# A change to a kernel

A Trainium2 kernel in raw Bass. Each change is traced through the code before it is run; then its result is given, and at the end why.

## The inputs

From the reference program:

~~~python
D_MODEL = 1024
BATCH = 1
SEQ = 1024
DEPTH = 1
MIX_W = D_MODEL
M_HEADS = 4
M_HEAD_DIM = MIX_W // (2 * M_HEADS)
M_W = M_HEADS * M_HEAD_DIM
M_CHUNK = 128
CONV_K = 5
N_GATE = 4 * M_HEADS
A_HEADS = 4
A_V_DIM = (MIX_W - M_W) // A_HEADS
A_NOPE = A_V_DIM
A_ROPE = A_NOPE // 2
A_W = A_HEADS * A_V_DIM
Q_LORA = 3 * D_MODEL // 8
KV_LORA = D_MODEL // 4
ROPE_BASE = 10000.0
Q_BLOCK = 128
N_GROUPS = 4
EXP_PER_GROUP = 8
N_EXPERTS = N_GROUPS * EXP_PER_GROUP
TOP_K = 2
D_EXPERT = D_MODEL // 2
MOE_BLOCK = 128
POS_OFFSET_MAX = 1024
LN_EPS = 1e-5
RMS_EPS = 1e-6
IN_SIZES = (M_W, M_W, M_W, M_W, N_GATE, Q_LORA, KV_LORA, A_ROPE)
N_IN = 4 * M_W + N_GATE + Q_LORA + KV_LORA + A_ROPE
kernel_name = 'hymba_mlstm_mla_hmoe_deepnorm_encoder'
_drawn_inputs = setup_inputs
def setup_inputs(seed: int = 0) -> dict:
    key = jax.random.key(seed)
    ks = iter(jax.random.split(key, 48))
    f32 = jnp.float32
    L, D = DEPTH, D_MODEL
    beta = (8.0 * DEPTH) ** -0.25
    def nrm(shape, scale):
        return scale * jax.random.normal(next(ks), shape, f32)
    x = nrm((BATCH, SEQ, D), 1.0)
    c = nrm((BATCH, D), 1.0)
    positions = (jnp.arange(SEQ, dtype=jnp.int32)[None, :]
                 + jax.random.randint(next(ks), (BATCH, 1), 0, POS_OFFSET_MAX, dtype=jnp.int32))
    fb = jnp.linspace(3.0, 6.0, M_HEADS, dtype=f32)
    zb = jnp.zeros((M_HEADS,), f32)
    gate_base = jnp.stack([zb, fb, zb, fb])
    return {
        'x': x,
        'c': c,
        'positions': positions,
        'w_ada': nrm((L, D, 6 * D), 0.5 * D ** -0.5),
        'b_ada': nrm((L, 6 * D), 0.02),
        'w_in': nrm((L, D, N_IN), D ** -0.5),
        'conv_w': nrm((L, CONV_K, 2 * M_W), CONV_K ** -0.5),
        'conv_b': nrm((L, 2 * M_W), 0.02),
        'gate_b': gate_base[None] + nrm((L, 4, M_HEADS), 0.1),
        'mh_norm_g': 1.0 + nrm((L, M_W), 0.02),
        'q_norm_g': 1.0 + nrm((L, Q_LORA), 0.02),
        'kv_norm_g': 1.0 + nrm((L, KV_LORA), 0.02),
        'w_uq': nrm((L, Q_LORA, A_HEADS * (A_NOPE + A_ROPE)), Q_LORA ** -0.5),
        'w_ukv': nrm((L, KV_LORA, A_HEADS * (A_NOPE + A_V_DIM)), KV_LORA ** -0.5),
        'attn_norm_g': 1.0 + nrm((L, A_W), 0.02),
        'w_out': nrm((L, MIX_W, D), beta * MIX_W ** -0.5),
        'ln1_g': 1.0 + nrm((L, D), 0.02),
        'ln1_b': nrm((L, D), 0.02),
        'w_rg': nrm((L, D, N_GROUPS), D ** -0.5),
        'b_rg': nrm((L, N_GROUPS), 0.01),
        'w_re': nrm((L, D, N_EXPERTS), D ** -0.5),
        'b_re': nrm((L, N_EXPERTS), 0.01),
        'w_gate': nrm((L, N_EXPERTS, D, D_EXPERT), D ** -0.5),
        'w_up': nrm((L, N_EXPERTS, D, D_EXPERT), D ** -0.5),
        'w_down': nrm((L, N_EXPERTS, D_EXPERT, D), beta * D_EXPERT ** -0.5),
        'ln2_g': 1.0 + nrm((L, D), 0.02),
        'ln2_b': nrm((L, D), 0.02),
    }
def setup_inputs(seed=0):
    import zlib
    import numpy as np
    out = dict(_drawn_inputs(seed))
    spreads = {}
    factors = {'conv_b': 8.0,
     'mh_norm_g': 22.0,
     'q_norm_g': 8.0,
     'kv_norm_g': 4.097,
     'attn_norm_g': 14.253,
     'b_rg': 8.0,
     'b_re': 5.828,
     'ln2_g': 7.73,
     'ln2_b': 7.83}
    for name, (base, spread) in spreads.items():
        noise = np.random.default_rng([zlib.crc32(name.encode()), seed]).standard_normal(out[name].shape)
        drawn = base * np.exp(spread * noise) if base else spread * noise
        out[name] = jnp.asarray(drawn.astype(out[name].dtype))
    for name, factor in factors.items():
        out[name] = (out[name] * factor).astype(out[name].dtype)
    return out
~~~

## The kernel

This version passes the check below. Parts that the changes do not touch are left out, as marked.

~~~python
from contextlib import ExitStack, contextmanager
import numpy as np
import concourse.bass as bass
from concourse import mybir
F32 = mybir.dt.float32
I32 = mybir.dt.int32
ALU = mybir.AluOpType
ACT = mybir.ActivationFunctionType
AX = mybir.AxisListType.X
P = 128
D = 1024
T = 1024
TT = T // P
KD = D // P
H = 4
HD = 128
# ... lines 17 to 24 left out
QSCALE = HD ** -0.5
# ... lines 26 to 69 left out
        self.eng, self.sem, self.n, self.off = eng, sem, 0, 0
# ... lines 71 to 90 left out
class Kernel:
# ... lines 92 to 98 left out
    def sem(self, name):
        self.live.append(self.nc.alloc_semaphore(name=name))
        return self.live[-1]
    def clear_semaphores(self, kept=()):
        self.nc.clear_and_free_semaphores([s for s in self.live if not any(s is k for k in kept)])
        self.nc.all_engine_barrier()
        self.live = list(kept)
# ... lines 106 to 112 left out
    def build(self):
        nc = self.nc
        with self.ctx:
            self.ps = self.ctx.enter_context(nc.psum_tensor("ps", [P, 8, 512], F32))
# ... lines 117 to 120 left out
            with ExitStack() as mix:
# ... lines 122 to 143 left out
                self.clear_semaphores(kept=[*self.s_gg, self.s_wkv])
# ... lines 145 to 158 left out
    def project_tokens(self):
        nc, ps, cst, mod = self.nc, self.ps, self.cst, self.mod
# ... lines 161 to 182 left out
        with ExitStack() as x, nc.Block() as block:
# ... lines 184 to 291 left out
            def _(act):
# ... lines 293 to 298 left out
                def partial(i):
# ... lines 300 to 303 left out
                    nc.scalar.copy(part[:, i % 2, 0:n], ps[:, 7, 0:n]).then_inc(s_part, 1)
# ... lines 305 to 307 left out
                def turned(t):
                    act.wait_ge(s_tr, t + 1)
                    nc.scalar.copy(self.uT[:, 0:4, t * P:(t + 1) * P], ps[:, 2 * t, :].rearrange("p (k t) -> p k t", k=4)).then_inc(s_ua, 1)
# ... lines 311 to 319 left out
                def latents(t):
                    act.wait_ge(s_g[3], t + 1)
                    nc.scalar.copy(self.ckv[:, t, :], ps[:, 5, 0:256])
                    nc.scalar.copy(self.kr[:, t, :], ps[:, 5, 256:320]).then_inc(s_e[3], 1)
                def first_latents(t):
                    at = first_at[t][3][1]
                    nc.scalar.copy(self.ckv[:, t, CKV2:KVL], ps[:, 5, at:at + KVL - CKV2])
                    nc.scalar.copy(self.kr[:, t, :], ps[:, 5, at + KVL - CKV2:at + 208]).then_inc(s_e[3], 1)
# ... lines 328 to 432 left out
    def project_channels(self, up):
        nc, ps = self.nc, self.ps
# ... lines 435 to 466 left out
        with ExitStack() as x, nc.Block() as block:
# ... lines 468 to 497 left out
            def _(sp):
# ... lines 499 to 528 left out
                with nc.allow_non_contiguous_dma("one sum to a chunk"):
# ... lines 530 to 595 left out
            def _(act):
# ... lines 597 to 608 left out
                for c in range(7):
# ... lines 610 to 613 left out
                    a.copy(raw[:, j, 2:T + 2], ps[:, 2 * j:2 * j + 2, :].rearrange("p a b -> p (a b)")).then_inc(s_raw[j], 1)
# ... lines 615 to 620 left out
                a.copy(raw[:, 1, 2:T // 2 + 2], ps[:, 2, :]).then_inc(s_lraw, 1)
# ... lines 622 to 627 left out
                a.copy(raw[:, 1, T // 2 + 2:T + 2], ps[:, 3, :]).then_inc(s_lraw, 1)
# ... lines 629 to 675 left out
                def convolved(c):
                    j = c % 2
                    dve.wait_ge(s_raw[j], c // 2 + 1)
                    if c > 1:
                        dve.wait_ge(s_act[j], c // 2)
                    ch.link(v.tensor_scalar(acc[:, j], raw[:, j, 0:T], cw[:, c, 0:1], cw[:, c, 5:6], ALU.mult, ALU.add))
                    for tap in range(1, 5):
                        op = v.scalar_tensor_tensor(out=acc[:, j], in0=raw[:, j, tap:tap + T], scalar=cw[:, c, tap:tap + 1],
                                                    in1=acc[:, j], op0=ALU.mult, op1=ALU.add)
                        if tap < 4:
                            ch.link(op)
                    op.then_inc(s_cv[j], 1)
                    dve.wait_ge(s_cv[j], c // 2 + 1)
                def convolved_last():
                    dve.wait_ge(s_act[1], 3)
                    for n, (t0, t1) in enumerate(SPLIT):
                        dve.wait_ge(s_lraw, n + 1)
                        part = acc[:, 1, t0:t1]
                        ch.link(v.tensor_scalar(part, raw[:, 1, t0:t1], cw[:, 7, 0:1], cw[:, 7, 5:6], ALU.mult, ALU.add))
                        for tap in range(1, 5):
                            op = v.scalar_tensor_tensor(out=part, in0=raw[:, 1, t0 + tap:t1 + tap], scalar=cw[:, 7, tap:tap + 1], in1=part,
                                                        op0=ALU.mult, op1=ALU.add)
                            if tap < 4:
                                ch.link(op)
                        op.then_inc(s_lcv, 1)
                        dve.wait_ge(s_lcv, n + 1)
                def columns():
                    dve.wait_ge(s_b, 1)
                    ch.link(v.tensor_copy(flat(bcol[:]), ps[:, 4, 0:64]))
                    ch.link(v.tensor_tensor(flat(self.acol[:]), flat(g2[:, 0]), flat(bcol[:]), ALU.subtract))
                    v.tensor_copy(ahc[:], self.acol[:].rearrange("p d c h -> p d h c")).then_inc(s_a, 1)
                def turned():
                    dve.wait_ge(s_at, 1)
                    v.tensor_copy(aT[:, 0:P], ps[0:64, 5, 0:P]).then_inc(s_atc, 1)
                    v.tensor_copy(aT[:, P:P + 1], ps[0:64, 5, P:P + 1]).then_inc(s_atc, 1)
                def maxima():
                    dve.wait_ge(s_rows, 48)
                    st = step[:].rearrange("h d c t -> h d (c t)")
                    v.tensor_tensor_scan(rows[:, 0, :], st[:, 0, :], rows[:, 0, :], 0.0, ALU.add, ALU.max).then_inc(s_M, 1)
                    v.tensor_tensor_scan(rows[:, 1, :][:, ::-1], st[:, 1, :][:, ::-1], rows[:, 1, :][:, ::-1], 0.0, ALU.add, ALU.max).then_inc(s_M, 1)
                def m_columns():
                    dve.wait_ge(s_mc, 1)
                    ch.link(v.tensor_copy(mcol[:, 1], ps[:, 6, 0:64].rearrange("p (d h c) -> p d c h", d=2, h=H)))
                    v.tensor_tensor(flat(mcol[:, 0]), flat(mcol[:, 1]), flat(bcol[:]), ALU.add).then_inc(s_mb, 1)
                def factors():
                    dve.wait_ge(s_mb2, 1)
                    ch.link(v.tensor_copy(mend[:].rearrange("p d q c h -> p (d q c h)"), ps[:, 7, 0:128]))
                    ch.link(v.memset(self.mext[:], 0.0))
                    ch.link(v.tensor_copy(self.mext[:, 0, 2:TT + 1, :], mend[:, 0, 0, 0:TT - 1, :]))
                    ch.link(v.tensor_copy(self.mext[:, 1, 1:TT, :], mend[:, 1, 0, 1:TT, :]))
                    for d in range(2):
                        ch.link(v.tensor_tensor(self.wg[:, d], self.acol[:, d], mend[:, d, 1], ALU.subtract))
                        op = v.tensor_tensor(self.dec[:, d], self.mext[:, d, 1:TT + 1, :], mend[:, d, 1], ALU.subtract)
                        if d == 0:
                            ch.link(op)
                    op.then_inc(s_f, 1)
                dve.wait_ge(s_cw, 96)
                convolved(0)
                columns()
                convolved(1)
                turned()
                convolved(2)
                convolved(3)
                maxima()
                convolved(4)
                convolved(5)
                m_columns()
                convolved(6)
                factors()
                convolved_last()
    def late_part(self, pool, ch, n, w):
        g = self.nc.gpsimd
        pool.wait_ge(self.s_lw[LATE_HOME[n]], 16 * LATE_HOME[:n + 1].count(LATE_HOME[n]))
        ch.link(g.tensor_tensor(w, w, self.ca[:].unsqueeze(2).to_broadcast([P, KD, PC]), ALU.mult))
        ch.link(g.tensor_tensor(w[:, 0:4, :], w[:, 0:4, :], w[:, 4:8, :], ALU.add))
        ch.link(g.tensor_tensor(w[:, 0:2, :], w[:, 0:2, :], w[:, 2:4, :], ALU.add))
        g.tensor_tensor(self.late_parts[:, n % AHEAD, :], w[:, 0, :], w[:, 1, :], ALU.add).then_inc(self.s_lpart, 1)
    def mlstm(self, up):
        nc, ps = self.nc, self.ps
        N = ("mm", "w", "a", "sc", "kt", "p", "kw", "q", "o", "cm", "h", "cn")
# ... lines 756 to 761 stand in the diff
        s_lpart = self.s_lpart
        w_ada = self.i["w_ada"].rearrange("(p k) n -> p k n", k=KD)
        self.hdir = self.uT[:].rearrange("p (d a) (c n) -> p d (a c) n", d=2, c=2)
        self.s_gg, self.s_wkv = [self.sem(f"lat_g_loaded{j}") for j in range(2)], self.sem("w_ukv_loaded")
        self.wkv = self.mod[:, 0:2, :]
        with ExitStack() as x, nc.Block() as block:
            sb = lambda n, s: self.sb(n, s, ctx=x)
            mb1, w, ab, p, q, kw = (sb(n, [P, 2, H, P]) for n in ("m_spread_odd", "W", "ab", "pT", "qs", "kw"))
            mb = [self.mb0, mb1]
            cst8 = sb("Caug", [P, 2, H, HD + 1])
            den = sb("den", [P, 2, H])
            hn = HD + 1
            w_late = [self.w_late0, sb("w_ada_late", [P, KD, PC])[:]]
            late_rows = [self.mod[:, 2, :], self.mod[:, 3, :], self.mod[:, 4, :], self.gate2[:]]
            late = lambda n: late_rows[n // 4][:, n % 4 * PC:(n % 4 + 1) * PC]
            HALVES = [(i, d) for i in range(TT) for d in range(2)]
            chunk = lambda i, d: i if d == 0 else TT - 1 - i
            cols = lambda i, d: slice(chunk(i, d) * P, (chunk(i, d) + 1) * P)
            @block.sync
            def _(sp):
                def modulation(n):
                    if n > AHEAD + 1:
                        sp.wait_ge(s_lpart, n - 1)
                    at = EARLY * 512 + n * PC
                    sp.dma_start(w_late[LATE_HOME[n]], w_ada[:, :, at:at + PC]).then_inc(s_lw[LATE_HOME[n]], 16)
                def maxima(i, d):
                    if i > 1:
                        sp.wait_ge(S["mm"][d], i - 1)
                        sp.wait_ge(S["a"][d], i - 1)
                    sp.dma_start(mb[i % 2][:, d], self.md[d][:, cols(i, d)].partition_broadcast(P)).then_inc(s_mb[d][i % 2], 16)
                def bias(r):
                    at = EARLY * 512 + r * D
                    sp.dma_start(late_rows[r], self.i["b_ada"][at:at + D].partition_broadcast(P)).then_inc(s_lb[r], 16)
                maxima(*HALVES[2])
                maxima(*HALVES[3])
                bias(0)
                modulation(AHEAD + 1)
                maxima(*HALVES[4])
                maxima(*HALVES[5])
                for k in range(len(HALVES) - 2):
                    if k + 6 < len(HALVES):
                        maxima(*HALVES[k + 6])
                    if k % 2 == 0 and 2 <= k <= 12:
                        modulation(AHEAD + 1 + k // 2)
                    if k % 4 == 1 and k // 4 < 3:
                        bias(k // 4 + 1)
                with nc.allow_non_contiguous_dma("gains with a channel to a partition"):
                    sp.dma_start(self.lat_g[:, 0:QL // P], self.i["q_norm_g"].rearrange("(k p) -> p k", p=P)).then_inc(self.s_gg[0], 16)
                    sp.dma_start(self.lat_g[:, QL // P:], self.i["kv_norm_g"].rearrange("(k p) -> p k", p=P)).then_inc(self.s_gg[1], 16)
                sp.wait_ge(s_lpart, len(HALVES) - 1)
                sp.dma_start(self.wkv, self.i["w_ukv"].rearrange("(k p) n -> p k n", p=P)).then_inc(self.s_wkv, 16)
            @block.gpsimd
            def _(pool):
                ch = Chain(pool, s_lsum)
                for n in range(AHEAD, len(HALVES)):
                    pool.wait_ge(s_ls, n - AHEAD + 1)
                    self.late_part(pool, ch, n, w_late[LATE_HOME[n]])
            @block.scalar
            def _(act):
                a = nc.scalar
                def decays(i, d):
                    c = chunk(i, d)
                    act.wait_ge(s_mb[d][i % 2], 16 * (i // 2 + 1))
                    if i > 0:
                        act.wait_ge(S["q"][d], i)
                    for h in range(H):
                        op = a.activation(ab[:, d, h, :], mb[i % 2][:, d, h, :], ACT.Exp, bias=self.mext[:, d, c + 1, h:h + 1], scale=-1.0)
                    op.then_inc(S["a"][d], 1)
                    act.wait_ge(S["mm"][d], i + 1)
                    for h in range(H):
                        op = a.activation(w[:, d, h, :], w[:, d, h, :], ACT.Exp, bias=self.acol[:, d, c, h:h + 1], scale=-1.0)
                    op.then_inc(S["w"][d], 1)
                def keys(i, d):
                    if i == TT - 1:
                        return
                    act.wait_ge(S["kt"][d], i + 1)
                    if i > 0:
                        act.wait_ge(S["cm"][d], i)
# ... lines 840 to 861 stand in the diff
                def key_turns(i, d):
                    if i == TT - 1:
                        return
                    if d == 1:
                        pe.wait_ge(S["kw"][0], i + 1)
                    elif i > 0:
                        pe.wait_ge(S["kw"][1], i)
                    for h in range(H):
                        m = t.transpose(ps[:, 2, h * P:(h + 1) * P], self.qkT[:, 4 + h, cols(i, d)], self.c(C_ID))
                    m.then_inc(S["kt"][d], 1)
                def outer(i, d):
                    c = chunk(i, d)
                    pe.wait_ge(S["p"][d], i + 1)
                    pe.wait_ge(S["q"][d], i + 1)
                    if i > 0:
                        pe.wait_ge(S["cn"][d], i)
                    if d == 1:
                        pe.wait_ge(S["h"][0], i + 1)
                    elif i > 0:
                        pe.wait_ge(S["h"][1], i)
                    for h in range(H):
                        o = ps[:, 3 + h // 2, (h % 2) * hn:(h % 2 + 1) * hn]
                        t.matmul(o, p[:, d, h, :], self.vaug[:, c, h, :], start=True, stop=False)
                        m = t.matmul(o, q[:, d, h, :], cst8[:, d, h, :], start=False, stop=True)
                    m.then_inc(S["o"][d], 1)
                def memory(i, d):
                    c = chunk(i, d)
                    if i == TT - 1:
                        return
                    pe.wait_ge(S["kw"][d], i + 1)
                    if d == 1:
                        pe.wait_ge(S["cn"][0], i + 1)
                    elif i > 0:
                        pe.wait_ge(S["cn"][1], i)
                    for h in range(H):
                        m = t.matmul(ps[:, 5 + h // 2, (h % 2) * hn:(h % 2 + 1) * hn], kw[:, d, h, :], self.vaug[:, c, h, :], start=True, stop=True)
                    m.then_inc(S["cm"][d], 1)
                def spread(n):
                    pe.wait_ge(s_lpart, n + 1)
                    if n > 0:
                        pe.wait_ge(s_late, n)
                    t.matmul(ps[:, 7, PC:2 * PC], self.c(C_ONE), self.late_parts[:, n % AHEAD, :], start=True, stop=True).then_inc(s_ls, 1)
                scores(0, 0)
                key_turns(0, 0)
                scores(0, 1)
                key_turns(0, 1)
                pe.wait_ge(s_c0, 1)
                for k, (i, d) in enumerate(HALVES):
                    outer(i, d)
                    memory(i, d)
                    if k + 2 < len(HALVES):
                        scores(*HALVES[k + 2])
                        key_turns(*HALVES[k + 2])
                    spread(k)
                self.keep_clocked(2, 3)
            @block.vector
            def _(dve):
                v = nc.vector
                ch = Chain(dve, s_v)
                po = ps[:, 3:5, 0:2 * hn].rearrange("p b (h e) -> p b h e", h=2)
                def masked(i, d):
                    dve.wait_ge(s_mb[d][i % 2], 16 * (i // 2 + 1))
                    if i > 0:
# ... lines 925 to 935 stand in the diff
                                           op0=ALU.mult, op1=ALU.mult).then_inc(S["q"][d], 1)
                def rows(i, d):
                    c = chunk(i, d)
                    dve.wait_ge(S["o"][d], i + 1)
                    den4 = den[:, d].rearrange("p (b h a) -> p b h a", b=2, a=1)
                    em4 = self.emm[:, d, c:c + 1, :].rearrange("p a (b h) -> p b h a", b=2)
                    ch.link(v.scalar_tensor_tensor(out=den4, in0=po[:, :, :, HD:hn], scalar=-1.0, in1=em4, op0=ALU.mult, op1=ALU.max))
                    ch.link(v.tensor_tensor(den4, den4, po[:, :, :, HD:hn], ALU.max))
                    ch.link(v.reciprocal(den[:, d], den[:, d]))
                    v.tensor_tensor(self.hdir[:, d, c:c + 1, :].rearrange("p a (b h e) -> p (a b) h e", b=2, h=2),
                                    po[:, :, :, 0:HD], den4.to_broadcast([P, 2, 2, HD]), ALU.mult).then_inc(S["h"][d], 1)
                def state(i, d):
                    if i == TT - 1:
                        return
                    dve.wait_ge(S["cm"][d], i + 1)
                    if i > 0:
                        dve.wait_ge(S["cn"][d], i)
                    for h in range(H):
                        op = v.scalar_tensor_tensor(out=cst8[:, d, h, :], in0=cst8[:, d, h, :], scalar=self.dec[:, d, chunk(i, d), h:h + 1],
                                                    in1=ps[:, 5 + h // 2, (h % 2) * hn:(h % 2 + 1) * hn], op0=ALU.mult, op1=ALU.add)
                    op.then_inc(S["cn"][d], 1)
                def modulated(k):
                    if k % 4 == 0:
                        dve.wait_ge(s_lb[k // 4], 16)
                    dve.wait_ge(s_ls, k + 1)
                    v.scalar_tensor_tensor(out=late(k), in0=ps[:, 7, PC:2 * PC], scalar=0.0 if k // 4 == 1 else 1.0, in1=late(k),
                                           op0=ALU.add, op1=ALU.add).then_inc(s_late, 1)
                masked(0, 0)
                masked(0, 1)
                v.memset(cst8[:], 0.0).then_inc(s_c0, 1)
                dve.wait_ge(s_c0, 1)
                weighted(0, 0)
                weighted(0, 1)
                masked(1, 0)
                for k, (i, d) in enumerate(HALVES):
                    if k > 0:
                        modulated(k - 1)
                    if k + 3 < len(HALVES):
                        masked(*HALVES[k + 3])
                    rows(i, d)
                    state(i, d)
                    if k + 2 < len(HALVES):
                        weighted(*HALVES[k + 2])
                modulated(len(HALVES) - 1)
    def attention(self):
        with ExitStack() as at:
            self.latent_projections(at)
            self.attend()
    def latent_projections(self, at):
        nc, ps = self.nc, self.ps
        s_w, s_wkv, s_gg, s_v = self.sem("w_uq_loaded"), self.s_wkv, self.s_gg, self.sem("lat_dve")
        s_n, s_kr, s_tr, s_cT, s_tre = (self.sem(n) for n in ("lat_normed", "kr_tile", "lat_transposed", "latT_ready", "krT_copied"))
        s_qn, s_kn, s_qr, s_va = (self.sem(n) for n in ("qn_product", "kn_product", "qr_product", "va_product"))
        s_qne, s_kne, s_qrot, s_vae, s_qrt, s_qrte = (self.sem(n) for n in ("qn_copied", "kn_copied", "qr_rotated", "va_copied", "qr_transposed", "qrT_copied"))
        self.qnT = self.sb("qnT", [P, TT + 1, H, P], ctx=at)
        self.qrT = self.sb("qrT", [P, TT + 1, 2, P], ctx=at)
        self.knT = self.sb("knT", [P, H, T], ctx=at)
        self.krT = self.sb("krT", [P, T], ctx=at)
        self.va = self.sb("va", [P, TT, H * HD], ctx=at)
        s_cen, s_sq, s_var, s_std = (self.sem(n) for n in ("mln_centred", "mln_squared", "mln_var", "mln_std"))
        NL = QL // P + KVL // P
        with ExitStack() as x, nc.Block() as block:
            wq = self.sb("w_uq", [P, QL // P, H * (HD + RO)], ctx=x)[:]
            wkv = self.wkv
            sq = self.sb("mln_sq", [P, H, HD], ctx=x)[:]
            sm = self.sb("mln_sum", [P, 2, H], ctx=x)
            by_head = lambda ap: ap.rearrange("p (h e) -> p h e", h=H)
            hf, hb, hm = (lambda t: by_head(self.hdir[:, 0, t, :])), (lambda t: by_head(self.hdir[:, 1, t, :])), (lambda t: by_head(self.hm[:, t, :]))
            bc = lambda ap: ap.unsqueeze(2).to_broadcast([P, H, HD])
            gg = self.lat_g
            tn = self.sb("lat_tile", [P, QL + KVL + 2 * RO], ctx=x)
            cT = self.sb("latT", [P, 2, NL, P], ctx=x)
            qr = self.sb("qr_tile", [P, H, RO], ctx=x)
            tmp = self.sb("qr_tmp", [P, H, 32], ctx=x)
            @block.sync
            def _(sp):
                sp.dma_start(wq, self.i["w_uq"].rearrange("(k p) n -> p k n", p=P)).then_inc(s_w, 16)
            @block.gpsimd
            def _(pool):
                nc.gpsimd.memset(self.qnT[:, TT:TT + 1], 0.0)
# ... lines 1016 to 1071 left out
            def _(act):
# ... lines 1073 to 1075 left out
                def key_tile(t):
                    act.wait_ge(s_tr, t + 1)
                    a.copy(tn[:, QL + KVL:].rearrange("p (a b c) -> p a b c", a=1, b=2), self.kr2[:, bass.ds(t, 1)]).then_inc(s_kr, 1)
                def turned(t, j):
# ... lines 1080 to 1083 left out
                    a.copy(self.krT[:, bass.ds(t * P, P)], ps[:, NL // 4, (NL % 4) * P:(NL % 4 + 1) * P]).then_inc(s_tre, 1)
                def copies(t):
                    act.wait_ge(s_qn, t + 1)
                    a.copy(self.qnT[:, bass.ds(t, 1)], ps[:, 2, :].rearrange("p (a h t) -> p a h t", a=1, h=H)).then_inc(s_qne, 1)
                    act.wait_ge(s_va, t + 1)
                    a.copy(self.va[:, bass.ds(t, 1), :], ps[:, 5, :].rearrange("p (a n) -> p a n", a=1)).then_inc(s_vae, 1)
                    act.wait_ge(s_qrt, t + 2)
                    a.copy(self.qrT[:, bass.ds(t, 1)], ps[:, 6, 0:2 * P].rearrange("p (a b t) -> p a b t", a=1, b=2)).then_inc(s_qrte, 1)
# ... lines 1092 to 1167 left out
    def attend(self):
        nc, ps = self.nc, self.ps
        s_q, s_S, s_nm, s_p, s_t, s_td, s_ta, s_o, s_oe, s_v = (self.sem(n) for n in (
            "q_tile", "pair_scores", "neg_max", "probs", "probs_turned", "pT_dve", "pT_act", "attn_out", "attn_copied", "att_dve"))
        with ExitStack() as x, nc.Block() as block:
# ... lines 1173 to 1226 left out
            def _(act):
                a = nc.scalar
                a.copy(qs[:], self.qnT[:, 0])
                a.copy(qrs[:], self.qrT[:, 0]).then_inc(s_q, 1)
# ... lines 1231 to 1234 left out
                def turned(n, j):
                    act.wait_ge(s_t, n + 1)
                    if j == 0:
                        a.copy(pT[:, 0, 4:8, :], ps[:, 5, :].rearrange("p (k t) -> p k t", k=4)).then_inc(s_ta, 1)
                    else:
                        a.copy(pT[:, 1].rearrange("p k t -> p (k t)"), ps[:, 4:6, :].rearrange("p a b -> p (a b)")).then_inc(s_ta, 1)
                with act.Fori(0, TT) as t:
                    for g in range(2):
# ... lines 1243 to 1246 left out
                        if g == 0:
                            act.wait_ge(s_S, t * 2 + 2)
                            a.copy(qs[:], self.qnT[:, bass.ds(t + 1, 1)].rearrange("p a h t -> p (a h) t"))
                            a.copy(qrs[:], self.qrT[:, bass.ds(t + 1, 1)].rearrange("p a h t -> p (a h) t")).then_inc(s_q, 1)
# ... lines 1251 to 1284 left out
    def output_projection(self):
        nc, ps, mod = self.nc, self.ps, self.mod
# ... lines 1287 to 1294 left out
        with ExitStack() as x, nc.Block() as block:
# ... lines 1296 to 1333 left out
            def _(act):
# ... lines 1335 to 1339 left out
                def turned(t):
                    for half in range(2):
# ... lines 1342 to 1344 left out
                        a.copy(hT[:, t % 2, 4 * half:4 * half + 4, :].rearrange("p k t -> p (k t)"), ps[:, half, :]).then_inc(s_hT, 1)
# ... lines 1346 to 1351 left out
                def u2_turned(t):
                    for half in range(2):
# ... lines 1354 to 1356 left out
                        a.copy(uT[:, 4 * half:4 * half + 4].rearrange("p k t -> p (k t)"), ps[:, 4 + half, :]).then_inc(s_uT, 1)
                def logits(t):
                    act.wait_ge(s_l, t + 1)
                    a.copy(self.lg[:, t, :], ps[:, 6, 0:NG + E]).then_inc(s_le, 1)
# ... lines 1361 to 1487 left out
    def experts(self):
        nc, ps, ctx = self.nc, self.ps, self.ctx
# ... lines 1490 to 1514 left out
        with ExitStack() as x, nc.Block() as block:
# ... lines 1516 to 1784 left out
            def _(act):
# ... lines 1786 to 1796 left out
                a.copy(xT[:].rearrange("p k t -> p (k t)"), ps[:, 0:2, :].rearrange("p a b -> p (a b)")).then_inc(s_xT, 1)
                act.wait_ge(s_lxt, 1)
                a.copy(xlT[:].rearrange("p k t -> p (k t)"), ps[:, 7, 0:KD * LC]).then_inc(s_lxT, 1)
                with turns(act, n) as b:
# ... lines 1801 to 1804 left out
                    a.copy(xT[:].rearrange("p k t -> p (k t)"), ps[:, 0:2, :].rearrange("p a b -> p (a b)")).then_inc(s_xT, 1)
# ... lines 1806 to 1809 left out
                    a.copy(xlT[:].rearrange("p k t -> p (k t)"), ps[:, 0, 0:KD * LC]).then_inc(s_lxT, 1)
# ... lines 1811 to 1986 left out
~~~

## The check

Each version is built for the chip and then run in the instruction-level simulator with its race detector on. The run must end, and the outputs must be finite and agree with the reference within bounds. A version can fail by a data race, a semaphore race, a deadlock, NaN or inf, wrong values, a read of memory that it has not written, or a refusal by the build. The simulator fills memory that was never written with NaN and refuses most reads of bytes that still belong to an earlier tile. The race detector takes semaphore waits and drains, with what follows from them, as order. Queue order serves between TensorE's matmuls and transposes, except in the row-tile case below; on another engine it does not order a compute instruction's write after an earlier compute instruction's read, whatever the distance. It also counts as data races, when nothing orders them, two engines on one PSUM bank and 32-partition quadrant, reads included; two matmuls from different row tiles of one tiling mode into one bank and quadrant; and two Pool instructions in which different Q7 cores both read or both write the same 16 partitions, the cores being counted from each operand's start partition. A wait on an engine's compute instruction covers its earlier compute instructions. Most reads of SBUF or PSUM bytes last written under another tensor's name are refused, padding included.

## Change 1, to the kernel above

~~~diff
--- before.py
+++ after.py
@@ -756,6 +756,7 @@
         S = {n: [self.sem(f"ml_{n}{d}") for d in range(2)] for n in N}
         s_mb = self.s_mb
         s_v, s_c0 = self.sem("ml_dve"), self.sem("ml_state0")
+        s_keep = [self.sem(f"ml_scores_kept{d}") for d in range(2)]
         s_lw = self.s_lw
         s_lb = [self.sem(f"b_ada_late_loaded{r}") for r in range(4)]
         s_lsum, s_ls, s_late = (self.sem(n) for n in ("late_sums", "late_spread", "late_ready"))
@@ -840,22 +841,33 @@
                     for h in range(H):
                         op = a.mul(kw[:, d, h, :], ps[:, 2, h * P:(h + 1) * P], self.wg[:, d, chunk(i, d), h:h + 1])
                     op.then_inc(S["kw"][d], 1)
+                def kept(i, d):
+                    if i >= TT // 2:
+                        return
+                    act.wait_ge(S["sc"][d], i + 1)
+                    a.copy(self.hdir[:, 1 - d, chunk(i, d), :], ps[:, d, :]).then_inc(s_keep[d], 1)
                 decays(0, 0)
                 keys(0, 0)
+                kept(0, 0)
                 decays(0, 1)
                 keys(0, 1)
+                kept(0, 1)
                 decays(1, 0)
                 for k in range(len(HALVES)):
                     if k + 3 < len(HALVES):
                         decays(*HALVES[k + 3])
                     if k + 2 < len(HALVES):
                         keys(*HALVES[k + 2])
+                        kept(*HALVES[k + 2])
             @block.tensor
             def _(pe):
                 t = nc.tensor
                 def scores(i, d):
+                    if i >= TT // 2:
+                        return
                     if i > 0:
                         pe.wait_ge(S["p"][d], i)
+                        pe.wait_ge(s_keep[d], i)
                     for h in range(H):
                         m = t.matmul(ps[:, d, h * P:(h + 1) * P], self.qkT[:, 4 + h, cols(i, d)], self.qkT[:, h, cols(i, d)], start=True, stop=True)
                     m.then_inc(S["sc"][d], 1)
@@ -925,11 +937,16 @@
                         dve.wait_ge(S["p"][d], i)
                     v.tensor_tensor(w[:, d], mb[i % 2][:, d], self.c((C_MFW, C_MBW)[d]).unsqueeze(1).to_broadcast([P, H, P]), ALU.add).then_inc(S["mm"][d], 1)
                 def weighted(i, d):
-                    dve.wait_ge(S["sc"][d], i + 1)
+                    if i < TT // 2:
+                        dve.wait_ge(S["sc"][d], i + 1)
+                        kq = ps[:, d, :]
+                    else:
+                        dve.wait_ge(s_keep[1 - d], TT - i)
+                        kq = self.hdir[:, d, chunk(i, d), :]
                     dve.wait_ge(S["w"][d], i + 1)
                     if i > 0:
                         dve.wait_ge(S["o"][d], i)
-                    v.scalar_tensor_tensor(out=p[:, d], in0=ps[:, d, :].rearrange("p (h t) -> p h t", h=H), scalar=QSCALE, in1=w[:, d],
+                    v.scalar_tensor_tensor(out=p[:, d], in0=kq.rearrange("p (h t) -> p h t", h=H), scalar=QSCALE, in1=w[:, d],
                                            op0=ALU.mult, op1=ALU.mult).then_inc(S["p"][d], 1)
                     dve.wait_ge(S["a"][d], i + 1)
                     v.scalar_tensor_tensor(out=q[:, d], in0=self.qkT[:, 0:H, cols(i, d)], scalar=QSCALE, in1=ab[:, d],
~~~

### Trace

1. The diff, hunk by hunk.
- Hunk 1: two new semaphores, `s_keep[0]` and `s_keep[1]`.
- Hunk 2, ScalarE: new `kept(i, d)` for i < 4. It waits on `S["sc"][d]`, copies PSUM bank d into `self.hdir[:, 1 - d, chunk(i, d), :]` and increments `s_keep[d]`. It is called after each `keys`.
- Hunk 2, TensorE: `scores` returns for i >= 4 and gains `pe.wait_ge(s_keep[d], i)`.
- Hunk 3, VectorE: `weighted` reads bank d for i < 4. For i >= 4 it reads `self.hdir[:, d, chunk(i, d), :]` after `s_keep[1 - d] >= TT - i`.

2. Shapes and operands. `uT` is indexed `[:, 0:4, t * P:(t + 1) * P]` elsewhere. The view `"p (d a) (c n) -> p d (a c) n"` with d=2, c=2 on [P, 8, 1024] gives [P, 2, 8, 512]. One chunk row is 512 elements, equal to `ps[:, d, :]`, which `scores` fills with 4 heads × 128 columns. The view is of `uT` itself, so the tensor name is unchanged. ScalarE may read PSUM and write SBUF. The new `in0` is SBUF, so the VectorE instruction has two SBUF inputs, and both start at partition 0, in one quadrant.

3. Values. `scores(i, d)` is K·Qᵀ of chunk `chunk(i, d)`, with no direction-dependent operand; the mask lives in `w`. Forward i=0..3 covers chunks 0..3, backward i=0..3 covers chunks 7..4.
- `weighted(4, 0)`: chunk 4, reads `hdir[:, 0, 4]`, written by `kept(3, 1)` (chunk 7−3 = 4, slot 1−1 = 0), the fourth increment of `s_keep[1]`. The wait is `TT - i` = 4. Match.
- `weighted(5, 1)`: chunk 2, reads `hdir[:, 1, 2]`, written by `kept(2, 0)`, third increment; wait 3. Match.
- `weighted(7, 1)`: chunk 0, written by `kept(0, 0)`, first increment; wait 1. Match.
Every read row has a writer before it, and the arithmetic is the same.

4. Does the parked row collide with `rows`? `rows(i, 0)` writes `hdir[:, 0, i]`; for i < 4 these are rows 0..3, while `kept(·, 1)` parks in `hdir[:, 0, 4..7]`. `rows(i, 1)` for i < 4 writes `hdir[:, 1, 7..4]`, while `kept(·, 0)` parks in `hdir[:, 1, 0..3]`. Disjoint. For i >= 4, `rows(i, d)` overwrites the row that `weighted(i, d)` read. It waits `S["o"][d] >= i + 1`; `outer(i, d)` waits `S["p"][d] >= i + 1`, incremented by that very read. The semaphore chain orders the write after the read.

5. Bank d: TensorE against its readers. `scores(i, d)` for i = 1..3 waits `S["p"][d] >= i` (VectorE's read of the previous scores) and `s_keep[d] >= i` (ScalarE's copy of them). Both readers wait `S["sc"][d] >= i + 1` before reading. The writer is ordered on both sides by those lines.

6. Bank d: the two readers against each other. Bank d now has two reading engines: `a.copy(..., ps[:, d, :])` on ScalarE and the first `scalar_tensor_tensor` of `weighted` on VectorE, all 128 partitions each. The Trainium skill, PSUM — Partial Sum Buffer, states that two engines on one bank and quadrant at once collide, a ScalarE read with a VectorE read included, and the check counts this as a data race. Does any wait order `kept(i, d)` against `weighted(i, d)`?

7. Half (0, 0). ScalarE order: `decays(0, 0)`, `keys(0, 0)`, `kept(0, 0)`. VectorE's `weighted(0, 0)` waits before its PSUM read on:
- `S["sc"][0] >= 1`, a TensorE increment made before either read;
- `S["w"][0] >= 1`, incremented by the last activation of `decays(0, 0)`, which stands before `kept(0, 0)` in ScalarE's stream. A wait covers earlier instructions of that engine, not later ones;
- earlier VectorE waits in `masked(0, 0)` and `masked(0, 1)` on the `s_mb` DMAs, and `s_c0` on its own memset.
None follows from the copy. For i < 4 `weighted` has no wait on `s_keep`.

8. The other direction for (0, 0). Before the copy ScalarE has waited on `s_mb[0][0]`, `S["mm"][0] >= 1` (from `masked(0, 0)`, ahead of `weighted(0, 0)`), `S["kt"][0] >= 1` and `S["sc"][0] >= 1`. `key_turns(0, 0)` and `scores(0, 0)` carry no waits for i=0, d=0. None follows from `S["p"][0]`. So the ScalarE read and the VectorE read of bank 0 are unordered both ways. They also start close together: VectorE is released by the end of `decays(0, 0)`, and ScalarE reaches the copy after the four `a.mul` of `keys(0, 0)`.

9. The remaining halves.
- (0, 1): `kept(0, 1)` follows `decays(0, 1)` and `keys(0, 1)`. `weighted(0, 1)` waits `S["w"][1] >= 1`, again from before the copy. ScalarE's waits lead back to `masked(0, 1)` and `key_turns(0, 1)`, not to `S["p"][1]`. Bank 1 is open in the same manner.
- Loop trip k=0: ScalarE runs `decays(1, 1)`, `keys(1, 0)`, `kept(1, 0)`. `weighted(1, 0)` waits `S["w"][0] >= 2` from `decays(1, 0)`, issued earlier, and `S["o"][0] >= 1` from `outer(0, 0)`. `keys(1, 0)` waits `S["cm"][0] >= 1`, which goes back to `weighted(0, 0)` only. Unordered.
- Trip k=5, the last parked half (3, 1), repeats the pattern with `S["w"][1] >= 4`. From k=6 on, neither engine reads banks 0 and 1.

10. Deadlock. `scores(1, 0)` at TensorE trip k=0 waits `s_keep[0] >= 1`; `kept(0, 0)` needs only `S["sc"][0] >= 1`, already issued. `kept(1, 0)` needs `S["sc"][0] >= 2`, and `scores(1, 0)` stands ahead of `key_turns(1, 0)`, which `keys(1, 0)` has just waited for. `weighted(4, 0)` at VectorE trip k=6 needs `kept(3, 1)` from ScalarE trip k=5, which needs `scores(3, 1)` at TensorE trip k=5; that waits `S["p"][1] >= 3` from VectorE trip k=3. Every wait points backwards, so no cycle forms.

11. Removed waits. For i >= 4 `scores` drops `S["p"][d] >= i`; it guarded only bank d, no longer written then, and `outer(i, d)` itself waits `S["p"][d] >= i + 1`. `weighted` drops `S["sc"][d]`, which now ends at 4, the highest value waited for. Each `s_keep[d]` has one incrementing engine and ends at 4.

12. The first write of `kept(0, 0)` into `uT` against the previous phase's reads of `uT` depends on the block boundary between the two phases, whose calls in `build` are left out.

13. Weighing. Indices, counts and values hold, and no cycle exists. One fault stands: ScalarE's `a.copy` from `ps[:, d, :]` and VectorE's read of the same bank in `weighted` have no semaphore between them, for all eight halves with i < 4. The missing order is a property of the waits, so it holds on every schedule, first at half (0, 0) on bank 0. The expected outcome is a data race reported as a PSUM bank conflict between two readers.

Verdict before the run: it fails with a data race (chance of passing: 4 in 100).

### Result

The version failed with a data race.

~~~text
PsumBankConflict: PSUM bank conflict (core 0): DVE READ(ps) and the earlier Activation READ(ps) both use PSUM bank 0, partitions 0-31, and nothing orders them: the earlier instruction is Activation instruction #109 and engine DVE is only synchronized with Activation instructions through #104.
Prior Instruction I-1639 : ACT TensorCopy wait:S[ml_sc0]>=1 out=[dt.float32@uT_set+4096:[[8192, 128], [1, 512]]] in=[dt.float32@ps_set:[[4096, 128], [1, 512]]]  update:S[ml_scores_kept0]++1
Current Instruction I-2343 : DVE TensorScalarPtr wait:S[ml_w0]>=1 out=[dt.float32@pT_set:[[1024, 128], [1, 512]]] in=[dt.float32@ps_set:[[4096, 128], [1, 512]], 0.08838834764831845, dt.float32@W_set:[[1024, 128], [1, 512]]] op0=AluOpType.mult reverse0=False op1=AluOpType.mult reverse1=False apply_transpose=False is_tensor_scalar_addr=False is_scalar_tensor_tensor=True is_tensor_tensor_scan=False negate_second_output=False  update:S[ml_p0]++1
~~~

## Trying a fix

Steps 7 and 8 found this fault: DVE I-2343, waiting on `ml_w0` >= 1, knows Activation only through #104, while the copy I-1639 is Activation #109. Both read bank 0. `weighted` needs a wait on `s_keep[d]`, which also carries the `S["sc"][d]` order.

~~~diff
--- before.py
+++ after.py
@@ -939,5 +939,5 @@
                 def weighted(i, d):
                     if i < TT // 2:
-                        dve.wait_ge(S["sc"][d], i + 1)
+                        dve.wait_ge(s_keep[d], i + 1)
                         kq = ps[:, d, :]
                     else:
~~~

`kept(i, d)` waits `S["sc"][d] >= i + 1`, so its increment orders matmul, copy and VectorE read in all eight early halves. The new risk is a deadlock: `kept(*HALVES[k + 2])` stands behind `decays(*HALVES[k + 3])`, which needs `masked(*HALVES[k + 3])`. That call precedes `weighted(*HALVES[k + 2])` on VectorE, and the prologue keeps the same order. Counts of `s_keep[d]` reach 4, the highest wait. A hidden fault at a left-out line remains possible but unlikely. Chance of passing: 92 in 100.

The patched version passed the check.

The run confirms the new order and the absence of deadlock in the simulator; the patched version was not run on a chip. The patch cures the fault. It gives up the overlap of `weighted` with `keys` and the copy for i < 4. In the forecast, "the prologue keeps the same order" is false: `masked(1, 0)` follows `weighted(0, 1)`, harmlessly, since `decays(1, 0)` also follows `kept(0, 1)`.

## Why change 1 failed

The rule is the message's and agrees with the Trainium skill, PSUM — Partial Sum Buffer: two engines on one bank and quadrant collide, reads included. There the chip raises an error and colliding readers mostly get wrong data, so an overlap harms a chip too (not run). Before the change VectorE was the only reader of these banks in this block, and `S["sc"][d]` and `S["p"][d]` ordered it against TensorE.

The trace in hindsight. The forecast before the first run was right, by the real cause. Steps 6 to 8 decided it, and the message names the pair that they found, on bank 0. The four `a.mul` of `keys(0, 0)` fit the distance between its two Activation numbers. Step 2 inferred the shape of `uT` from its uses, the declaration being left out; the printed row of 8192 and offset 4096 agree with it. Step 12 rested on left-out lines; the patched version makes the same write into `uT` at the same place, and the check found no race on it. The trace named no second fault, and the passing run showed none.

To carry over. When a change brings a second engine to a PSUM bank and 32-partition quadrant that another engine uses, even where both only read, check that a wait or a chain of waits orders the two accesses. Here both readers waited on the matmul, and VectorE also on an earlier ScalarE instruction; neither orders the two reads.
